# A change to a kernel

A Trainium2 kernel in raw Bass. Each change is traced through the code before it is run; then its result is given, and at the end why.

## The inputs

From the reference program:

~~~python
D_MODEL = 1024
BATCH = 1
SEQ = 512
DEPTH = 2
GRID_W = 64
CTX_LEN = 256
HEAD_DIM = 64
ROPE_THETA = 10000.0
EPS = 1e-6
Q_BLOCK = 128
A_Q_HEADS = 8
A_KV_HEADS = 2
A_WIDTH = A_Q_HEADS * HEAD_DIM
A_KV_WIDTH = A_KV_HEADS * HEAD_DIM
B_WIDTH = D_MODEL // 2
B_WINDOWS = (2, 4, 8, 16)
B_GROUPS = len(B_WINDOWS)
B_GROUP_W = B_WIDTH // B_GROUPS
EVEN_IN = A_WIDTH + 2 * A_KV_WIDTH + B_WIDTH
EVEN_MIX = A_WIDTH + B_WIDTH
C_Q_HEADS = 16
C_KV_HEADS = 4
C_WIDTH = C_Q_HEADS * HEAD_DIM
C_KV_WIDTH = C_KV_HEADS * HEAD_DIM
ODD_IN = C_WIDTH + 2 * C_KV_WIDTH
WINDOW = 128
N_SIDE = WINDOW // Q_BLOCK
BAND_BLOCKS = 2 * N_SIDE + 1
BAND_LEN = BAND_BLOCKS * Q_BLOCK
FFN_HIDDEN = int(math.ceil(8 * D_MODEL / 3 / 256)) * 256
N_EVEN = (DEPTH + 1) // 2
N_ODD = DEPTH // 2
NORM_EPS = 1e-6
A_HEADS = 8
A_NOPE = 64
A_ROPE = 32
A_KV_RANK = 128
A_V_DIM = 64
A_SCALE = (A_NOPE + A_ROPE) ** -0.5
IDX_HEADS = 8
IDX_DIM = 64
TOPK_MAX = 256
B_HEADS = 4
B_QK_DIM = 64
C_HEADS = 16
def setup_inputs(seed=0):
    out = dict(first_inputs(seed))
    for name, value in second_inputs(seed + 1).items():
        if name != "x":
            out[name + "_2"] = value
    return out
def setup_inputs(seed=0):
    import zlib
    import numpy as np
    out = dict(_drawn_inputs(seed))
    spreads = {}
    factors = {'g_pre_mix': 2.685,
     'we_q_gain': 8.0,
     'we_k_gain': 8.0,
     'wo_sink': 64.0,
     'norm_mix_2': 6.447,
     'norm_ffn_2': 6.014,
     'norm_final_2': 8.096,
     'ev_kv_gain_2': 8.0,
     'ev_lambda_2': 7.579,
     'ev_subln_2': 8.0,
     'od_cmp_pe_2': 4.639}
    for name, (base, spread) in spreads.items():
        noise = np.random.default_rng([zlib.crc32(name.encode()), seed]).standard_normal(out[name].shape)
        drawn = base * np.exp(spread * noise) if base else spread * noise
        out[name] = __import__('jax').numpy.asarray(drawn.astype(out[name].dtype))
    for name, factor in factors.items():
        out[name] = (out[name] * factor).astype(out[name].dtype)
    return out
~~~

## The kernel

This version passes the check below. Parts that the changes do not touch are left out, as marked.

~~~python
import math
from contextlib import ExitStack, contextmanager
import numpy as np
import concourse.bass as bass
from concourse import mybir
F32 = mybir.dt.float32
F32R = mybir.dt.float32r
BF16 = mybir.dt.bfloat16
ALU = mybir.AluOpType
ACT = mybir.ActivationFunctionType
AX = mybir.AxisListType
P = 128
D = 1024
DC = D // P
SEQ = 512
CTX = 256
TOK = SEQ + CTX
QT = SEQ // P
HD = 64
# ... lines 20 to 40 left out
    def __init__(self, eng, sem):
        self.eng, self.sem, self.n, self.i, self.per, self.base = eng, sem, 0, None, 0, 0
# ... lines 43 to 65 left out
        self.sems = {}
        self.counted = []
        self.slab_count = 0
        self.side_in = 0
# ... lines 70 to 77 left out
    def reserve(self, name, n):
        self.sem(name)
        if name not in self.counted:
            self.counted.append(name)
            self.total[name] = 1
        base = self.total[name]
        self.total[name] = base + n
        return base
# ... lines 86 to 90 left out
    def at(self, name, shape, dt, offset):
        return self.nc.alloc_sbuf_tensor_at(name, shape, dt, offset=self.base0 + offset)
# ... lines 93 to 95 left out
    def __init__(self, kit):
        self.kit = kit
        self.prev = self.next = None
        kit.stages.append(self)
    def sync(self, sp):
        pass
    def tensor(self, pe):
        pass
    def vector(self, dve, chain):
        pass
    def scalar(self, act, chain):
        pass
# ... lines 108 to 110 left out
    def __init__(self, kit):
        super().__init__(kit)
        kit.reserve("w_lo_ready", 2)
        kit.reserve("slab_mm", 2)
        kit.reserve("psum_free0", 1)
        kit.reserve("psum_free1", 1)
        kit.reserve("o_free", 2)
# ... lines 118 to 123 left out
    def __init__(self, kit, cols, shift, groups, hi, lo, twice=False):
        self.kit, self.cols, self.shift, self.groups, self.hi, self.lo, self.twice = kit, cols, shift, groups, hi, lo, twice
        self.T = groups[-1][1]
        self.shift_at = (SEQ, TOK + 2) if twice else (self.T,)
        self.b = {n: kit.reserve(n, c) for n, c in (("pre_hi", DC), ("pre_lo", DC), ("mean_ready", 1), ("r_ready", 1))}
# ... lines 129 to 146 left out
        at = slice(c, c + 1) if isinstance(c, int) else bass.ds(c, 1)
# ... lines 148 to 152 left out
        at = slice(c, c + 1) if isinstance(c, int) else bass.ds(c, 1)
# ... lines 154 to 163 left out
    def __init__(self, kit, w, cols_in, x_in, consts_in, rest_in, masks):
        super().__init__(kit)
        self.w, self.cols_in, self.x_in, self.consts_in, self.rest_in, self.masks = w, cols_in, x_in, consts_in, rest_in, masks
        for name in ("cols_in", "x_in", "consts_in", "rest_in", "silu_0", "silu_c", "mod_mm", "mod_row", "mod_turn", "mod_done", "x_sq", "x_acc"):
            kit.sem(name)
        for c in range(DC):
            kit.sem(f"mod_in{c}")
        self.pre = Pre(kit, kit.scale_mix[:, 0], kit.shift_mix[:, 0], X_CTX, kit.h_hi, kit.h_lo)
# ... lines 172 to 175 left out
        for dst, src in self.cols_in:
            sp.dma_start(dst, src).then_inc(k.sems["cols_in"], 16)
        chunk(0)
        for dst, src in self.x_in:
# ... lines 180 to 182 left out
        for dst, src in self.consts_in:
# ... lines 184 to 187 left out
        for dst, src in self.rest_in:
# ... lines 189 to 255 left out
def modulated(k, dve, l, name, groups):
    part = ("shift_mix", "scale_mix", "gate_mix", "shift_ffn", "scale_ffn", "gate_ffn").index(name)
    gain = (None, 0, 1, None, 2, 3)[part]
    dst = (k.shift_mix, k.scale_mix, k.gate_mix, k.shift_ffn, k.scale_ffn, k.gate_ffn)[part]
# ... lines 260 to 268 left out
class ModRows:
    def __init__(self, kit, w, first, count, per, groups, parts, gated=False):
        self.kit, self.w, self.first, self.per, self.groups, self.parts = kit, w, first, per, groups, parts
# ... lines 272 to 281 left out
    def load(self, act, m, i, e):
# ... lines 283 to 288 left out
    def sums(self, dve, m, i, e):
# ... lines 290 to 301 left out
    def finish(self, dve, chain):
        k = self.kit
        at = slice(self.first, self.first + self.turns * self.per)
# ... lines 305 to 309 left out
def spread_columns(pe, k, out, cols, g, width):
    n = P // g
    for i in range(width // P):
        for e in range(g):
            ins = pe.matmul(out[e * n:(e + 1) * n, i * P:(i + 1) * P], cols[:, i * g + e:i * g + e + 1].to_broadcast([P, n]), k.ident[:], start=True, stop=True)
    return ins
# ... lines 316 to 319 left out
def means(pe, k, bank, squares, T, start=True, stop=True):
    for g, (t0, t1) in enumerate(((0, SEQ), (SEQ, T))[:1 + (T > SEQ)]):
        ins = pe.matmul(k.ps[:, bank + g, 0:t1 - t0], k.ones[:], squares[:, t0:t1], start=start, stop=stop, skip_group_check=True)
    return ins
def inverse_root(act, chain, k, out, mean):
    chain.link(act.activation(out, mean, ACT.Ln, bias=k.eps[:, 0:1]))
    return act.activation(out, out, ACT.Exp, scale=-0.5)
class Gate(Stage):
    def __init__(self, kit, groups, cols, norm_cols, shift, hi, lo, twice=False):
        super().__init__(kit)
        self.groups, self.cols, self.T = groups, cols, groups[-1][1]
        kit.stages[-2].feed(self)
        self.b = {n: kit.reserve(n, c) for n, c in (("y_mean", 1), ("y_rstd", 1), ("gate_t", DC), ("gate_x", DC), ("sq_ready", DC), ("sq_used", DC - 1))}
        self.pre = Pre(kit, norm_cols, shift, groups, hi, lo, twice)
# ... lines 334 to 369 left out
    def __init__(self, kit, src, cols, dst):
        super().__init__(kit)
        self.src, self.cols, self.dst, self.T = src, cols, dst, SEQ
        kit.stages[-2].feed(self)
        self.b = {n: kit.reserve(n, 1) for n in ("y_mean", "y_rstd")}
    def scalar(self, act, chain):
        k, r = self.kit, flat(self.kit.ps[:, 6:8])[:, :self.T]
        act.wait_ge(k.sems["y_mean"], self.b["y_mean"] + 1)
        inverse_root(act, chain, k, r, r).then_inc(k.sems["y_rstd"], 1)
    def vector(self, dve, chain):
        k, b, T = self.kit, self.b, self.T
        r = flat(k.ps[:, 6:8])
        dve.wait_ge(k.sems["y_rstd"], b["y_rstd"] + 1)
        for c in range(DC):
            dve.scalar_tensor_tensor(self.dst[:, c], self.src[:, c, 0:T], self.cols[:, 0, c:c + 1], r[:, 0:T], ALU.mult, ALU.mult)
class Linear(Stage):
    def __init__(self, kit, w, hi, lo, groups, mode, dst=None, segs=None, rows=None, norm=None, post=None, tiles=None, close=False, latent=()):
        super().__init__(kit)
        self.rows, self.norm, self.post = rows, norm, post
# ... lines 389 to 392 left out
        self.w, self.hi, self.lo, self.mode, self.dst = w, hi, lo, mode, dst
# ... lines 394 to 403 left out
        self.b_lo = kit.reserve("w_lo_ready", M)
# ... lines 405 to 430 left out
    def square(self, act, m, e):
        k, T = self.kit, self.T
        act.activation(k.f_sq[:, e % 2, :T].unsqueeze(1), self.tile(m), ACT.Square, scale=D ** -0.5).then_inc(k.sems["sq_ready"], 1)
# ... lines 434 to 456 left out
    def sync(self, sp):
        k = self.kit
        def load(m, i, e):
# ... lines 460 to 470 left out
    def high(self, act, m, i, e):
        k, s = self.kit, self.slot(e)
        act.wait_ge(k.sems[f"raw_in{s}"], self.turn(i, e) * 16 + 16)
        act.wait_ge(k.sems["slab_mm"], m + (self.b_mm - 1))
        act.activation(k.w_hi[:, s, 0:self.KT * P], k.w_raw[:, s, 0:self.KT * P], ACT.Copy).then_inc(k.sems["w_hi_ready"], 1)
    def first_high(self, act):
        self.high(act, 0, 0, 0)
        self.high(act, 1, 0, 1)
    def empty(self, eng, scale, m, e, last=False):
        k, s, T = self.kit, self.slot(e), self.T
        eng.wait_ge(k.sems["slab_mm"], m + (self.b_mm + 1))
        dst, src = self.tile(m), self.main(s).unsqueeze(1)
        tokens = self.tokens
        if self.norm:
            r = k.n_r[:, :T].unsqueeze(1)
            if self.latent and m in self.latent:
                tokens, two = X_ONLY, lambda ap: ap.rearrange("p (a b) -> p a b", a=2)
                dst, src, r = dst[:, :, 0:SEQ], k.ps[:, 2 * s:2 * s + 2, 0:SEQ // 2], two(k.n_r[:, 0:SEQ])
# ... lines 489 to 526 left out
        k, rows = self.kit, self.rows
# ... lines 528 to 598 left out
    def low(self, pool, m, i, e):
        k, s = self.kit, self.slot(e)
        pool.wait_ge(k.sems["w_hi_ready"], m + (self.b_hi + 1))
        ins = pool.tensor_tensor(k.w_lo[:, s, 0:self.KT * P], k.w_raw[:, s, 0:self.KT * P], k.w_hi[:, s, 0:self.KT * P].bitcast(F32), ALU.subtract)
        ins.then_inc(k.sems["w_lo_ready"], 1)
# ... lines 604 to 621 left out
    def two(self, pe, order):
        k, left, begun, low = self.kit, [sum(1 for x in order if isinstance(x, tuple) and x[0] == e) for e in range(2)], set(), set()
# ... lines 624 to 652 left out
    def products(self, pe):
        k = self.kit
        def tile(m, i, e, parts=None, wait=lambda part, c: None):
# ... lines 656 to 659 left out
            for g, (t0, t1) in enumerate(self.columns(m) if self.latent else self.groups):
                low = g > 0
                for n, (part, c) in enumerate(parts):
                    w, h = ((k.w_hi, self.hi), (k.w_hi, self.lo), (k.w_lo, self.hi))[part]
                    if part == 2 and not low:
                        pe.wait_ge(k.sems["w_lo_ready"], m + (self.b_lo + 1))
                        low = True
# ... lines 667 to 677 left out
        if isinstance(a, Split):
            def wait(part, c):
                if c in a.chunks and part == 0:
                    pe.wait_ge(k.sems["split_hi"], a.b + a.chunks.index(c) + 1)
                if c in a.chunks and part == 1:
                    pe.wait_ge(k.sems["split_lo"], a.b_lo + a.chunks.index(c) + 1)
# ... lines 684 to 699 left out
        if a and a.post:
            def sums():
                pe.wait_ge(k.sems["sq_used"], a.b_sum + a.M)
                means(pe, k, 4, k.n_acc, self.T).then_inc(k.sems["mean_ready"], 1)
# ... lines 704 to 720 left out
    def vector(self, dve, chain):
# ... lines 722 to 724 left out
        if self.mode == "gated":
            r = self.like(k.n_r)
            gate, up = self.slot(0), self.slot(1)
# ... lines 728 to 760 left out
        for m0, m1, scale in self.segs:
# ... lines 762 to 782 left out
class Rope(Stage):
    def __init__(self, kit, t, m0, m1, rot, table, hi=None, lo=None, lo0=0, T=SEQ):
# ... lines 785 to 792 left out
    def turns(self, eng, body, chain=None, per=0):
# ... lines 794 to 800 left out
    def at(self, m, first=None):
        first = self.m0 if first is None else first
        return bass.ds(m + first, 1) if not isinstance(m, int) else slice(first + m, first + m + 1)
# ... lines 804 to 806 left out
    def tensor(self, pe):
        k = self.kit
        def body(m, e):
            self.before(pe, "rot_sum", self.b_a, m, 2)
            pe.matmul(k.ps[:, e % 2, :], self.rot, self.t[:, self.at(m), 0:SEQ], start=True, stop=True).then_inc(k.sems["rot_mm"], 1)
        self.turns(pe, body)
# ... lines 813 to 829 left out
    def vector(self, dve, chain):
        k, T = self.kit, self.T
        def low(m, e):
            dve.wait_ge(k.sems["rot_hi"], m + (self.b_h + 1))
            dve.tensor_tensor(self.lo[:, self.at(m, self.lo0), 0:T], k.rot_q[:, e % 2, 0:T].unsqueeze(1), self.hi[:, self.at(m), 0:T].bitcast(F32),
                              ALU.subtract).then_inc(k.sems["rot_done"], 1)
# ... lines 836 to 862 left out
class RopeBeside:
# ... lines 864 to 866 left out
        self.kit, self.linear, self.half, self.table, self.rot_c, self.swapped = kit, linear, half, table, rot_c, swapped
# ... lines 868 to 875 left out
    def at(self, s):
        for n, tile in enumerate(self.tiles):
            if tile["slab"] == s:
                return n
        return None
    def count(self, name, n):
        return self.kit.sems[name], self.b[name] + n
    def split_no(self, n):
        return sum("lo" in tile for tile in self.tiles[:n + 1])
    def bank(self, n):
        return self.kit.ps[:, self.BANKS[n % len(self.BANKS)], :]
# ... lines 887 to 901 left out
    def tensor(self, pe, m):
        pass
# ... lines 904 to 912 left out
        S = self.kit.sems
# ... lines 914 to 951 left out
    def __init__(self, kit, linear, half, table, rot_c, swapped, tiles, first_v, v_tok, keys):
        super().__init__(kit, linear, half, table, rot_c, swapped, tiles)
        self.first_v, self.v_tok, self.keys = first_v, v_tok, keys
        self.b_keys = kit.reserve("keys_moved", 2)
        self.b_turned, self.b_tok = kit.reserve("v_turned", 4), kit.reserve("v_tok_in", 4)
# ... lines 957 to 972 left out
    def scalar(self, act, chain, m):
        super().scalar(act, chain, m)
        if self.copy(m):
            g, a, b = self.copy(m)
            act.wait_ge(*self.count("rot_hi", 2))
            act.activation(self.keys[g][64 * b:64 * b + 64, a, 0, :], self.tiles[g]["hi"][64 * a:64 * a + 64, :].bitcast(F32), ACT.Copy)
# ... lines 979 to 1000 left out
class CompressBeside(RopeBeside):
    BANKS = (4, 5)
    GATES, MAIN, SMALL = slice(0, 192), slice(192, 320), slice(320, 384)
    SCORES, TURNED, OUT, PAIRS, FIRST = 2, 3, 6, 8, 12
# ... lines 1005 to 1048 left out
        k, S = self.kit, self.kit.sems
# ... lines 1050 to 1070 left out
        k, S = self.kit, self.kit.sems
# ... lines 1072 to 1124 left out
    def scalar(self, act, chain, m):
        super().scalar(act, chain, m)
        k, S = self.kit, self.kit.sems
# ... lines 1128 to 1140 left out
        if m in (10, 11):
# ... lines 1142 to 1145 left out
            act.activation(k.gel[:, :, 0:CMP_N], self.bank7(self.MAIN).rearrange("p (g n) -> p g n", n=32)[:, :, 0:CMP_N], ACT.Gelu_apprx_tanh,
                           bias=k.pe_term[:, kind:kind + 1]).then_inc(S["comp_gel"], 1)
# ... lines 1148 to 1153 left out
        k, S = self.kit, self.kit.sems
# ... lines 1155 to 1188 left out
class ModBeside:
    def __init__(self, kit, linear, w, turns, loads, others=(), last=False):
        self.kit, self.linear, self.w, self.turns, self.loads, self.others, self.last = kit, linear, w, turns, loads, others, last
        self.made = set()
        linear.attach(self)
        for name in ("wide_in0", "wide_in1", "wide_used", "wide_row", "wide_turn"):
            kit.sem(name)
    def tensor(self, pe, m):
        k, S, n = self.kit, self.kit.sems, self.turns.get(m)
        if n is not None and n not in self.made:
# ... lines 1199 to 1210 left out
        k, S = self.kit, self.kit.sems
# ... lines 1212 to 1223 left out
    def vector(self, dve, chain, m):
        pass
    def finish(self, dve, chain):
# ... lines 1227 to 1233 left out
class FrontBeside:
    N, VALUES, HALVES = 5, 5, ((0, 0), (1, 1), (0, 1))
    def __init__(self, kit, first, linear, wide, rot, table, hi, lo, v_tok, keys, loads):
        self.kit, self.linear, self.wide, self.rot, self.table, self.hi, self.lo, self.v_tok = kit, linear, wide, rot, table, hi, lo, v_tok
        self.first, self.keys, self.loads = first, keys, loads
        kit.sem("side_in")
# ... lines 1240 to 1244 left out
    def count(self, name, n):
        return self.kit.sems[name], self.b[name] + n
# ... lines 1247 to 1250 left out
    def at(self, n):
        return self.linear.order[n]
    def cols(self, n):
        return slice(12 * (n % 2), 12 * (n % 2) + 12)
    def sums(self, q=0, width=12):
        return self.kit.ps[:, 5, CTX + q:CTX + q + width]
    def spread(self):
        return flat(self.kit.ps[:, 4:6])[:, :TOK]
    def tensor(self, pe, m):
        k, S = self.kit, self.kit.sems
# ... lines 1261 to 1292 left out
        k, S = self.kit, self.kit.sems
# ... lines 1294 to 1333 left out
    def vector(self, dve, chain, m):
        k, S = self.kit, self.kit.sems
# ... lines 1336 to 1345 left out
        if 0 <= n < self.N:
            gain, r = k.qk_gain[:, 2:3] if n == 0 else k.qk_gain[:, 0:1], self.spread()
# ... lines 1348 to 1371 left out
class LatentBeside(RopeBeside):
    BANKS = (6, 7)
    PAIRS, ROUNDS, LATENT, NOPE, VALUES = 4 * QT, TOPK // 8, 6, 8, 22
    def __init__(self, kit, linear, half, table, rot_c, swapped, tiles, loaded, w_uk):
        super().__init__(kit, linear, half, table, rot_c, swapped, tiles)
        self.loaded, self.w_uk = loaded, w_uk
        self.b_uk = kit.dma_count("uk_in", 1)
        self.b2 = {name: kit.reserve(name, n) for name, n in (
            ("iw_turned", 1), ("iw_in", 1), ("idx_mm", self.PAIRS), ("idx_relu", self.PAIRS), ("idx_acc", self.PAIRS),
            ("ckv_sq", 1), ("ckv_mean", 1), ("ckv_r", 1), ("ckv_n", 1), ("ckv_turned", 1), ("ckv_tok", 1),
            ("lat_mm", 4), ("lat_in", 4), ("vb_turned", 4), ("vb_in", 4), ("lam_dots", 1), ("lam_exp", 1))}
# ... lines 1383 to 1390 left out
        k, S = self.kit, self.kit.sems
# ... lines 1392 to 1442 left out
        k, S = self.kit, self.kit.sems
# ... lines 1444 to 1468 left out
    def gpsimd(self, pool, m):
        if m == 2:
            pool.wait_ge(self.kit.sems["side_in"], self.loaded)
        super().gpsimd(pool, m)
    def vector(self, dve, chain, m):
        k, S = self.kit, self.kit.sems
        if m == 0:
            dve.wait_ge(S["side_in"], self.loaded)
# ... lines 1477 to 1532 left out
class Transposes(Stage):
    def __init__(self, kit, batches):
        super().__init__(kit)
        self.batches = batches
        self.b_t = kit.reserve("tp_ready", len(batches))
        self.b_f = kit.reserve("tp_free", len(batches))
        self.b_h = kit.reserve("tp_hi", sum(1 for b in batches if b[3]))
    def bank(self, n):
        return 2 + n % 4
# ... lines 1542 to 1550 left out
    def scalar(self, act, chain):
        k, h = self.kit, 0
        for n, (_, parts, _, high) in enumerate(self.batches):
            if high:
                act.wait_ge(k.sems["tp_ready"], self.b_t + n + 1)
                high(act, k.ps[0:parts, self.bank(n), :]).then_inc(k.sems["tp_hi"], 1)
    def vector(self, dve, chain):
        k, h = self.kit, 0
        for n, (_, parts, out, high) in enumerate(self.batches):
# ... lines 1560 to 1564 left out
            out(dve, k.ps[0:parts, self.bank(n), :]).then_inc(k.sems["tp_free"], 1)
class Attend(Stage):
    def __init__(self, kit, J, batches, scores, tiles, slots, pv, prepare, marks, finish, pt, spread=False, sink=None, unroll=False, queries=None, meanwhile=None):
        super().__init__(kit)
        self.pt, self.unroll, self.meanwhile = pt, unroll or J <= 2, meanwhile
# ... lines 1570 to 1573 left out
        self.J, self.batches, self.scores = J, batches, scores
        self.tiles, self.slots, self.pv, self.prepare, self.marks, self.finish = tiles, slots, pv, prepare, marks, finish
        self.spread, self.sink = spread, sink
# ... lines 1577 to 1586 left out
    def turns(self, eng, body, chain=None, per=0):
# ... lines 1588 to 1598 left out
    def steps(self, eng, unit, batch, chain=None, per=0):
# ... lines 1600 to 1626 left out
    def gpsimd(self, pool, chain):
# ... lines 1628 to 1638 left out
        def turn(j, last):
            for n in range(self.B):
# ... lines 1641 to 1644 left out
                if self.meanwhile:
                    pool.wait_ge(k.sems["q_staged"], self.b_q + 4 * self.B * self.J if last else (j + 1) * (4 * self.B) + (self.b_q + 4 * n + 4))
# ... lines 1647 to 1652 left out
    def tensor(self, pe):
        k, S = self.kit, self.kit.sems
        def qk(j, u):
# ... lines 1656 to 1658 left out
            self.scores(pe, self.sc(u, 1024 if self.wide else 512), j, a, qi).then_inc(S["scores_ready"], 1)
# ... lines 1660 to 1695 left out
    def vector(self, dve, chain):
        k, S = self.kit, self.kit.sems
# ... lines 1698 to 1706 left out
        def prepare(j, u):
# ... lines 1708 to 1730 left out
        def output(j, n, i):
            if i == self.Z:
                done = "spread_ready" if self.spread else "pv_ready"
                dve.wait_ge(S[done], self.gb(j, n, done, 1))
                self.finish(dve, chain, k.ps[:, 6 + n % 2, :], j, n).then_inc(S["o_free"], 1)
# ... lines 1736 to 1743 left out
    def scalar(self, act, chain):
        k, S = self.kit, self.kit.sems
# ... lines 1746 to 1754 left out
        def unit(j, u, there):
# ... lines 1756 to 1758 left out
            if tr and nt > na:
                s0 = self.slots(n, qi)
                act.wait_ge(S["tr_b"], self.gt(j, u, "tr_b", 1))
                act.activation(self.turned(n, a, s0 + na, s0 + nt, i), k.ps[:, 5, 0:(nt - na) * P].rearrange("p (t c) -> p t c", c=P), ACT.Copy).then_inc(S["pt_b"], 1)
# ... lines 1763 to 1768 left out
        def output(j, n, i):
            if i == self.Z - 1 and self.spread:
                act.wait_ge(S["pv_ready"], self.gb(j, n, "pv_ready", 1))
                act.wait_ge(S["o_free"], self.gb(j, n, "o_free"))
                act.activation(k.spread[:], k.ps[:, 6 + n % 2, 256:512], ACT.Copy).then_inc(S["spread_ready"], 1)
        exp(0, 0)
# ... lines 1775 to 1783 stand in the diff
            ("tr_a", 0 if one else self.N), ("pt_a", 0 if one else self.N), ("tr_b", self.N), ("pt_b", self.N),
            ("pv_ready", self.B), ("spread_ready", self.B if spread else 0), ("o_free", self.B),
            ("part_ready", self.B if adds else 0), ("part_used", self.B if adds else 0))}
    def count(self, name, n):
        return self.kit.sems[name], self.b[name] + n
# ... lines 1789 to 1793 left out
        at = 8 * (p // QT % 2) + 2 * (p % QT)
# ... lines 1795 to 1798 left out
    def bank(self, p, a):
        return 4 + (p % 2 if self.one else a)
    def out(self, b):
        return self.kit.ps[:, 6 + b % 2, :]
    def tensor(self, pe):
        k, S = self.kit, self.kit.sems
        def qk(p):
            self.scores(pe, self.slot(p), p // QT, p % QT).then_inc(S["scores_ready"], 1)
# ... lines 1807 to 1818 left out
        def output(b):
# ... lines 1820 to 1826 left out
            self.pv(pe, self.out(b), b).then_inc(S["pv_ready"], 1)
# ... lines 1828 to 1839 left out
    def vector(self, dve, chain):
        k, S = self.kit, self.kit.sems
# ... lines 1842 to 1844 left out
        def take(b):
            dve.wait_ge(*self.count("spread_ready" if self.spread else "pv_ready", b + 1))
            if self.adds and b >= 2:
                dve.wait_ge(*self.count("part_used", b - 1))
            self.finish(dve, self.out(b), b).then_inc(S["o_free"], 1)
# ... lines 1850 to 1854 left out
        for p in range(self.N + 1):
            if p < self.N:
                dve.wait_ge(*self.count("probs_ready", p + 1))
                chain.link(dve.reciprocal(self.rinv(p), k.rowsum[:, p % 2, :]))
                self.prepare(dve, chain, self.rinv(p), self.probs(p), p // QT, p % QT).then_inc(S["prepared"], 1)
# ... lines 1860 to 1868 left out
    def scalar(self, act, chain):
        k, S = self.kit, self.kit.sems
        def exp(p):
            act.wait_ge(*self.count("neg_max", p + 1))
            for a in range(2):
                ins = act.activation(self.probs(p)[:, a], self.slot(p)[:, a], ACT.Exp, bias=k.nm[:, 2 * (p % 2) + a, 0:1], accum_out=k.rowsum[:, p % 2, a:a + 1])
            ins.then_inc(S["probs_ready"], 1)
        def spread(b):
            act.wait_ge(*self.count("pv_ready", b + 1))
# ... lines 1878 to 1883 stand in the diff
                exp(p + 1)
            n = p - 1
            if self.spread and n >= 3 and n % 2 == 1:
                spread((n - 3) // 2)
            if n >= 0:
                act.wait_ge(*self.count("tr_b", n + 1))
                act.activation(self.turned(n, 0 if self.one else 1), k.ps[:, self.bank(n, 1), 0:(n % QT + 1) * P].rearrange("p (t c) -> p t c", c=P), ACT.Copy).then_inc(S["pt_b"], 1)
        if self.spread:
            spread(self.B - 1)
    def gpsimd(self, pool, chain):
        if not self.adds:
            return
        for b in range(self.B):
            pool.wait_ge(*self.count("part_ready", b + 1))
            self.adds(pool, b).then_inc(self.kit.sems["part_used"], 1)
class Load(Stage):
    def __init__(self, kit, loads, wait=True):
        super().__init__(kit)
        self.wait = wait
        self.loads = loads
        self.b = kit.side_in
        kit.side_in += 16 * len(loads)
        kit.sem("side_in")
    def scalar(self, act, chain):
        for dst, src in self.loads:
            act.dma_start(dst, src).then_inc(self.kit.sems["side_in"], 16)
        if self.wait:
            act.wait_ge(self.kit.sems["side_in"], self.b + 16 * len(self.loads))
class Scale(Stage):
    def __init__(self, kit, steps):
        super().__init__(kit)
        self.steps = steps
    def vector(self, dve, chain):
        self.steps(dve, chain)
class HeadNorm(Stage):
    def __init__(self, kit, tiles, n, T):
        super().__init__(kit)
        self.tiles, self.n, self.T, self.g = tiles, n, T, P // n
        self.block = kit.block2[:, 0:P:HD] if n == HD else kit.ones[:, 0:1]
        c = len(tiles)
        self.b = {s: kit.reserve(s, m) for s, m in (("hn_sq", c), ("hn_sum", c), ("hn_std", 1), ("hn_rstd", 1), ("hn_spread", c), ("hn_done", c))}
    def col(self, i, q):
        at = (i * (self.T // P) + q) * self.g
        return slice(at, at + self.g)
    def scalar(self, act, chain):
        k, S, T = self.kit, self.kit.sems, self.T
        for i, (t, _) in enumerate(self.tiles):
            if i >= 2:
                act.wait_ge(S["hn_sum"], self.b["hn_sum"] + i - 1)
            act.activation(k.hn_sq[:, i % 2, :T], t, ACT.Square).then_inc(S["hn_sq"], 1)
        act.wait_ge(S["hn_sum"], self.b["hn_sum"] + len(self.tiles))
        n = self.col(len(self.tiles), 0).start
        act.activation(k.hn_col[:, 0:n], k.ps[:, 0, 0:n], ACT.Sqrt, bias=k.eps[:, 0:1], scale=1.0 / self.n).then_inc(S["hn_std"], 1)
    def tensor(self, pe):
        k, S, T = self.kit, self.kit.sems, self.T
        for i in range(len(self.tiles)):
            pe.wait_ge(S["hn_sq"], self.b["hn_sq"] + i + 1)
            for q in range(T // P):
                ins = pe.matmul(k.ps[:, 0, self.col(i, q)], k.hn_sq[:, i % 2, q * P:(q + 1) * P], self.block, start=True, stop=True)
            ins.then_inc(S["hn_sum"], 1)
        pe.wait_ge(S["hn_rstd"], self.b["hn_rstd"] + 1)
        for i in range(len(self.tiles)):
            if i >= 2:
                pe.wait_ge(S["hn_done"], self.b["hn_done"] + i - 1)
            spread_columns(pe, k, self.spread(i), k.hn_rcol[:, self.col(i, 0).start:self.col(i + 1, 0).start], self.g, T).then_inc(S["hn_spread"], 1)
    def spread(self, i):
        return flat(self.kit.ps[:, 2 + 2 * (i % 2):4 + 2 * (i % 2)])
    def vector(self, dve, chain):
        k, S, T = self.kit, self.kit.sems, self.T
        n = self.col(len(self.tiles), 0).start
        dve.wait_ge(S["hn_std"], self.b["hn_std"] + 1)
        dve.reciprocal(k.hn_rcol[:, 0:n], k.hn_col[:, 0:n]).then_inc(S["hn_rstd"], 1)
        for i, (t, gain) in enumerate(self.tiles):
            dve.wait_ge(S["hn_spread"], self.b["hn_spread"] + i + 1)
            dve.scalar_tensor_tensor(t, t, gain, self.spread(i)[:, :T], ALU.mult, ALU.mult).then_inc(S["hn_done"], 1)
class Products(Stage):
    def __init__(self, kit, jobs):
        super().__init__(kit)
        self.jobs = jobs
        self.b_m = kit.reserve("job_mm", len(jobs))
        self.b_f = kit.reserve("job_free", len(jobs))
        self.b_h = kit.reserve("job_hi", sum(1 for j in jobs if j[2]))
    def tensor(self, pe):
        k, S = self.kit, self.kit.sems
        for n, (mms, out, high) in enumerate(self.jobs):
# ... lines 1969 to 1972 left out
            last.then_inc(S["job_mm"], 1)
    def scalar(self, act, chain):
        k, S = self.kit, self.kit.sems
        for n, (_, out, high) in enumerate(self.jobs):
            if high:
                act.wait_ge(S["job_mm"], self.b_m + n + 1)
                high(act, k.ps[:, 2 * (n % 2):2 * (n % 2) + 2]).then_inc(S["job_hi"], 1)
    def vector(self, dve, chain):
        k, S, h = self.kit, self.kit.sems, 0
        for n, (_, out, high) in enumerate(self.jobs):
            dve.wait_ge(S["job_mm"], self.b_m + n + 1)
# ... lines 1984 to 1987 left out
def window_means(k, u, loads):
    def part(pool, chain, g, n):
        if g == 0 and n == 0:
            pool.wait_ge(k.sems["side_in"], loads)
# ... lines 1992 to 1998 left out
        src, step, at = 0, 1, 0
        while step < w:
            dst = 1 + at % 2
# ... lines 2002 to 2008 left out
class Split(Stage):
    def __init__(self, kit, tiles, in_place=False, chunks=()):
        super().__init__(kit)
        self.chunks = list(chunks)
        self.tiles, self.in_place = tiles, in_place
        self.b = kit.reserve("split_hi", len(tiles))
        self.b_lo = kit.reserve("split_lo", len(tiles))
    def scalar(self, act, chain):
        k, S = self.kit, self.kit.sems
        for n, (src, hi, lo) in enumerate(self.tiles):
            if n == 1 and self.next:
                self.next.first_high(act)
            if n >= 2 and self.in_place:
                act.wait_ge(S["split_lo"], self.b_lo + n - 1)
            if self.in_place:
                chain.link(act.activation(k.split_t[:, n % 2, :], src, ACT.Copy))
                src = k.split_t[:, n % 2, :]
            act.activation(hi, src, ACT.Copy).then_inc(S["split_hi"], 1)
    def gpsimd(self, pool, chain):
        if self.next:
            self.next.first_low(pool)
    def vector(self, dve, chain):
        k, S = self.kit, self.kit.sems
# ... lines 2032 to 2037 stand in the diff
        self.out, self.src = out, src
        kit.sem("stored")
    def scalar(self, act, chain):
        act.dma_start(self.out, self.src).then_inc(self.kit.sems["stored"], 16)
        act.wait_ge(self.kit.sems["stored"], 16)
class Step(Stage):
    def __init__(self, kit, act_part):
        super().__init__(kit)
        self.act_part = act_part
    def scalar(self, act, chain):
        self.act_part(act, chain)
def memory(kit):
    H, A, Y, TMP, W, C = 24576, 73984, 123136, 147712, 160000, 184576
    k, at = kit, kit.at
# ... lines 2052 to 2054 left out
    k.ha = (at("ha_hi", [P, DC, SEQ], F32R, H), at("ha_lo", [P, DC, SEQ], F32R, H + 16384))
# ... lines 2056 to 2074 left out
    k.qkv2, k.qkv2_hi = at("qkv2", [P, 26, SEQ], F32, A), at("qkv2_hi", [P, 26, SEQ], F32R, A)
# ... lines 2076 to 2080 left out
    k.pt_one = at("pt_one", [P, 2, 1, 4, 256], F32, H + 12288)
    k.parts = at("parts", [P, 2, 256], F32, H + 28672)
    k.spread = at("spread", [P, 256], F32, H + 30720)
# ... lines 2084 to 2088 left out
    k.hn_sq = at("hn_sq", [P, 2, TOK], F32, H)
# ... lines 2090 to 2096 left out
    k.w_pool = at("w_pool", [P, 4, P], F32, A + 77184)
    k.v_tok0 = at("v_tok0", [P, 6, P], F32, A + 79232)
    k.lo_1 = at("lo_1", [P, 8, SEQ], F32R, A + 36864)
    k.lo_k1 = at("lo_k1", [P, 2, TOK], F32R, A + 53248)
    k.v_tok = at("v_tok", [P, 6, 256], F32, A + 75776)
    k.lo_2 = at("lo_2", [P, 8, SEQ], F32R, A + 53248)
    k.qlat = at("qlat", [P, 8, SEQ], F32, H + 32768)
# ... lines 2104 to 2110 stand in the diff
    k.swapped2 = at("swapped2", [P, 2, SEQ], F32, A + 77824)
    k.rot_c1 = at("rot_c1", [P, 2, SEQ], F32, A + 65536)
    k.hi_k1 = at("hi_k1", [P, 2, TOK], F32R, A + 59392)
    k.rot_c3 = at("rot_c3", [P, 2, SEQ], F32, A + 67584)
    k.vs_tok = at("vs_tok", [P, QT, 256], F32, A + 71680)
    k.vw_tok = at("vw_tok", [P, QT, 256], F32, A + 75776)
# ... lines 2117 to 2126 left out
    k.ident, k.ones, k.rot_a, k.rot_b, k.block2 = (small(n, [P, P]) for n in ("ident", "ones", "rot_a", "rot_b", "block2"))
# ... lines 2128 to 2132 left out
    k.hn_col, k.hn_rcol = small("hn_col", [P, 64]), small("hn_rcol", [P, 64])
    k.eps = small("eps", [P, 1])
# ... lines 2135 to 2145 left out
    k.kv_gain, k.subln = small("kv_gain", [P, 1]), small("subln", [P, 2])
# ... lines 2147 to 2151 left out
    k.c_c = at("c_c", [P, D], F32, c[0])
    k.c_s, k.c_pt = at("c_s", [P, 2, 256], F32, c[0]), at("c_pt", [64, SEQ], F32, c[0] + 2048)
    k.chosen = small("chosen", [P, QT, SEQ], BF16)
    k.o_t = at("o_t", [P, 8, SEQ], F32, c[0])
# ... lines 2156 to 2161 stand in the diff
    k.w_uk = at("w_uk", [P, 4, P], F32, c[0] + 14336)
    k.wide_ring, k.mean = at("wide_ring", [P, 2, 16 * P], F32, c[0]), at("mean", [P, 4, TOK], F32, c[0])
    k.inv_cnt = k.mean
    k.mod_row = small("mod_row", [P, 2, 2, D])
# ... lines 2166 to 2179 left out
def split_out(k, h, chunk, cols, scale=None):
    T, (h_hi, h_lo) = cols, h
    s = scale if scale is not None else 1.0
    def high(act, psum):
        return act.activation(h_hi[:, chunk, T[0]:T[1]], psum, ACT.Copy, scale=s)
    def low(dve, psum):
        hi = h_hi[:, chunk, T[0]:T[1]].bitcast(F32)
        if scale is None:
            return dve.tensor_tensor(h_lo[:, chunk, T[0]:T[1]], psum, hi, ALU.subtract)
        return dve.scalar_tensor_tensor(h_lo[:, chunk, T[0]:T[1]], psum, scale, hi, ALU.mult, ALU.subtract)
    return high, low
def plan(k, d):
# ... lines 2192 to 2203 left out
    def rows(first, count, per, groups, parts, gated=False):
# ... lines 2205 to 2227 left out
    def pair_pv(v, terms, pt, units):
        def pv(pe, o, j, n):
# ... lines 2230 to 2237 left out
    def times_spread(dst):
        def finish(dve, chain, o, j, n):
# ... lines 2240 to 2245 left out
    in_ha = lambda c: (k.ha[0][:, c, :], k.ha[1][:, c, :])
# ... lines 2247 to 2271 left out
    def pool_job(g):
        def mms(pe, ps):
            for i, (t0, t1) in enumerate(X_CTX):
                yield pe.matmul(ps[:, i, 0:t1 - t0], k.w_pool[:, g, :], k.mean[:, g, t0:t1], start=True, stop=True)
        high, low = split_out(k, (k.h_hi, k.h_lo), 4 + g, (0, TOK), k.pool_scale[:, g:g + 1])
# ... lines 2277 to 2317 left out
    Load(k, [(k.table[:, 0], d["table64"]), (k.table[:, 1], d["table32"])], wait=False)
# ... lines 2319 to 2363 left out
    def prepare_diff(dve, chain, rinv, probs, j, qi):
        chain.mark(dve.tensor_tensor(k.rg[:, qi % 2, 0:1], rinv[:, 1:2], k.lam_s[:, 5:6], ALU.mult))
        chain.link(dve.tensor_scalar(probs[:, 0], probs[:, 0], rinv[:, 0:1], None, ALU.mult))
        return dve.scalar_tensor_tensor(probs[:, 1], probs[:, 1], k.rg[:, qi % 2, 0:1], probs[:, 0], ALU.mult, ALU.add)
    def diff_pv(pe, o, b):
        j, n = b // 2, b % 2
        for i, (slot, t, c0, c1) in enumerate(causal_terms(n)):
# ... lines 2371 to 2384 stand in the diff
    ffn(2, X_ONLY, k.hb, pre, post=odd)
    od_in = Linear(k, d["od_in"], *k.ha, X_ONLY, "copy", k.qkv2, [(0, 5, 1.0), (5, 9, HD ** -0.5), (9, 21, 1.0)], norm=odd, tiles=OD_TILES, close=True)
    keys_at = ((12, 8), (13, 9), (16, 10), (17, 11))
    CompressBeside(k, od_in, 32, k.table[:, 0], k.rot_c3, k.table[:, 1],
                   [{"slab": m} for m in range(2)]
                   + [{"slab": 5 + n, "hi": k.qkv2_hi[:, hi, :], "lo": k.lo_3[:, lo, :]} for n, (hi, lo) in enumerate(keys_at)]
                   + [{"slab": 9 + m, "plain": k.qkv2[:, m, :], "hi": k.q_hi[:, m, :], "lo": k.lo_3[:, m, :]} for m in range(8)],
# ... lines 2392 to 2413 left out
    def add_part(pool, b):
        kind, grp, j = turns3[b // 2]
        dst = k.o_t[:, 4 * grp + j, 256 * (b % 2):256 * (b % 2) + 256]
        return pool.tensor_tensor(dst, dst, k.parts[:, b % 2, :], ALU.add)
    PairAttend(k, len(turns3), scores3, pv3, gated, lambda dve, o, b: dve.tensor_tensor(k.parts[:, b % 2, :], o[:, 0:256], k.spread[:], ALU.mult),
               k.pt_pair, spread=True, adds=add_part)
    Split(k, [(k.o_t[:, m, :], *in_ha(m)) for m in range(8)], chunks=range(8))
    pre = Pre(k, k.gains2[:, 3], None, X_ONLY, *k.hb)
    Linear(k, d["od_out"], *k.ha, X_ONLY, "add", k.x, post=pre)
# ... lines 2423 to 2436 stand in the diff
        memory(k)
        k.ps = ctx.enter_context(nc.psum_tensor("ps", [P, 8, 512], F32))
        plan(k, d)
        names = ("pe", "act", "dve", "pool")
        done = {n: k.sem("met_" + n) for n in names}
# ... lines 2442 to 2596 left out
~~~

## The check

Each version is built for the chip and then run in the instruction-level simulator with its race detector on. The run must end, and the outputs must be finite and agree with the reference within bounds. A version can fail by a data race, a semaphore race, a deadlock, NaN or inf, wrong values, a read of memory that it has not written, or a refusal by the build. The simulator fills memory that was never written with NaN and refuses most reads of bytes that still belong to an earlier tile.

## Change 1, to the kernel above

~~~diff
--- before.py
+++ after.py
@@ -1775,9 +1775,11 @@
         exp(0, 1)
         self.steps(act, unit, output)
 class PairAttend(Stage):
-    def __init__(self, kit, J, scores, pv, prepare, finish, pt, one=False, spread=False, adds=None):
+    def __init__(self, kit, J, scores, pv, prepare, finish, pt, one=False, spread=False, adds=None, load=None):
         super().__init__(kit)
-        self.spread = spread
+        self.spread, self.load = spread, load
+        if load:
+            kit.side_in += 16
         self.J, self.N, self.B, self.scores, self.pv, self.prepare, self.finish, self.pt, self.one, self.adds = J, J * QT, J * 2, scores, pv, prepare, finish, pt, one, adds
         self.b = {s: kit.reserve(s, c) for s, c in (
             ("scores_ready", self.N), ("neg_max", self.N), ("probs_ready", self.N), ("prepared", self.N),
@@ -1878,6 +1880,8 @@
             if b >= 1:
                 act.wait_ge(*self.count("o_free", b))
             act.activation(k.spread[:], self.out(b)[:, 256:512], ACT.Copy).then_inc(S["spread_ready"], 1)
+        if self.load:
+            act.dma_start(*self.load).then_inc(S["side_in"], 16)
         exp(0)
         for p in range(self.N + 1):
             if p + 1 < self.N:
@@ -2032,6 +2036,86 @@
         for n, (src, hi, lo) in enumerate(self.tiles):
             dve.wait_ge(S["split_hi"], self.b + n + 1)
             dve.tensor_tensor(lo, k.split_t[:, n % 2, :] if self.in_place else src, hi.bitcast(F32), ALU.subtract).then_inc(S["split_lo"], 1)
+class HeadsOut(Split):
+    SUMS, OUT = 1, 4
+    def __init__(self, kit, up, w_in, normed, gain, loads):
+        super().__init__(kit, up + normed, chunks=range(len(up) + len(normed)))
+        self.up, self.w_in, self.normed, self.gain, self.loads = up, w_in, normed, gain, loads
+        kit.side_in += 16 * len(loads)
+        c = len(normed)
+        self.b_up = kit.reserve("job_mm", len(up))
+        self.h = {s: kit.reserve(s, m) for s, m in (("hn_sq", c), ("hn_sum", c), ("hn_std", 1), ("hn_rstd", 1), ("hn_spread", c), ("hn_done", c))}
+    def count(self, name, n):
+        return self.kit.sems[name], self.h[name] + n
+    def bank(self, i):
+        return self.kit.ps[:, self.OUT + i, :]
+    def sums(self, i):
+        return self.kit.ps[:, self.SUMS, i * QT:(i + 1) * QT]
+    def tensor(self, pe):
+        k, S = self.kit, self.kit.sems
+        def up(c):
+            for h in (2 * c, 2 * c + 1):
+                ins = pe.matmul(self.bank(c)[64 * (h % 2):64 * (h % 2) + 64, :], k.w_uv[:, h, :], self.up[c][0][:, h % 2, :], start=True, stop=True)
+            ins.then_inc(S["job_mm"], 1)
+        def square_sums(i):
+            pe.wait_ge(*self.count("hn_sq", i + 1))
+            for q in range(QT):
+                ins = pe.matmul(self.sums(i)[:, q:q + 1], k.out_sq[:, i % 2, q * P:(q + 1) * P], k.ones[:, 0:1], start=True, stop=True)
+            ins.then_inc(S["hn_sum"], 1)
+        pe.wait_ge(S["side_in"], self.w_in)
+        for i in range(3):
+            up(i)
+            square_sums(i)
+        square_sums(3)
+        up(3)
+        pe.wait_ge(*self.count("hn_rstd", 1))
+        for i in range(4):
+            pe.wait_ge(S["split_lo"], self.b_lo + i + 1)
+            spread_columns(pe, k, self.bank(i), k.hn_rcol[:, i * QT:(i + 1) * QT], 1, SEQ).then_inc(S["hn_spread"], 1)
+    def scalar(self, act, chain):
+        k, S = self.kit, self.kit.sems
+        def square(i):
+            if i >= 2:
+                act.wait_ge(*self.count("hn_sum", i - 1))
+            act.activation(k.out_sq[:, i % 2, :], self.normed[i][0], ACT.Square).then_inc(S["hn_sq"], 1)
+        def up_high(c):
+            act.wait_ge(S["job_mm"], self.b_up + c + 1)
+            act.activation(self.up[c][1], self.bank(c), ACT.Copy).then_inc(S["split_hi"], 1)
+        square(0)
+        square(1)
+        up_high(0)
+        square(2)
+        up_high(1)
+        square(3)
+        act.wait_ge(*self.count("hn_sum", 4))
+        act.activation(k.hn_col[:, 0:4 * QT], k.ps[:, self.SUMS, 0:4 * QT], ACT.Sqrt, bias=k.eps[:, 0:1], scale=1.0 / P).then_inc(S["hn_std"], 1)
+        up_high(2)
+        up_high(3)
+        for dst, src in self.loads:
+            act.dma_start(dst, src).then_inc(S["side_in"], 16)
+        self.next.first_high(act)
+        for i in range(4):
+            act.wait_ge(*self.count("hn_done", i + 1))
+            act.activation(self.normed[i][1], self.normed[i][0], ACT.Copy).then_inc(S["split_hi"], 1)
+    def vector(self, dve, chain):
+        k, S = self.kit, self.kit.sems
+        def low(n, src, tile):
+            dve.wait_ge(S["split_hi"], self.b + n + 1)
+            dve.tensor_tensor(tile[2], src, tile[1].bitcast(F32), ALU.subtract).then_inc(S["split_lo"], 1)
+        def norm(i):
+            dve.wait_ge(*self.count("hn_spread", i + 1))
+            dve.scalar_tensor_tensor(self.normed[i][0], self.normed[i][0], self.gain, self.bank(i), ALU.mult, ALU.mult).then_inc(S["hn_done"], 1)
+        low(0, self.bank(0), self.up[0])
+        low(1, self.bank(1), self.up[1])
+        dve.wait_ge(*self.count("hn_std", 1))
+        dve.reciprocal(k.hn_rcol[:, 0:4 * QT], k.hn_col[:, 0:4 * QT]).then_inc(S["hn_rstd"], 1)
+        low(2, self.bank(2), self.up[2])
+        low(3, self.bank(3), self.up[3])
+        norm(0)
+        for i in range(4):
+            if i < 3:
+                norm(i + 1)
+            low(4 + i, self.normed[i][0], self.normed[i])
 class Store(Stage):
     def __init__(self, kit, out, src):
         super().__init__(kit)
@@ -2104,7 +2188,6 @@
     k.iscore = at("iscore", [P, QT, SEQ], F32, A + 69632)
     k.ckv_tok = at("ckv_tok", [P, QT, P], F32, A + 2 * 4 * SEQ)
     k.ckv_s = at("ckv_s", [P, SEQ], F32, A + 3 * 4 * SEQ)
-    k.w_uv = at("w_uv", [P, 8, HD], F32, A + 53248)
     k.lo_3 = at("lo_3", [P, 12, SEQ], F32R, A + 43008)
     k.qs = at("qs", [P, 2, SEQ], F32R, A + 67584)
     k.swapped1 = at("swapped1", [P, 2, SEQ], F32, A + 71680)
@@ -2156,6 +2239,8 @@
     k.keys = [at(f"keys{n}", [P, 2, 2, TOK], F32R, o) for n, o in enumerate((c[0] + 4096, W + 8192))]
     k.o_1 = [at(f"o_1{n}", [P, 1, SEQ], F32, o + 2048 * n) for n, o in enumerate((c[0], c[0], A + 67584, A + 67584, *[c[0] - 4096] * 4))]
     k.w1k, k.w1v = (at(n, [P, CMP_LEN // 2, P], F32, c[0] + o) for n, o in (("w1k", 0), ("w1v", 8192)))
+    k.w_uv = at("w_uv", [P, 8, HD], F32, c[0])
+    k.out_sq = at("out_sq", [P, 2, SEQ], F32, c[0] + 8192)
     k.rel = at("rel", [P, 2, 2, SEQ], F32, c[0])
     k.rot_c2 = at("rot_c2", [P, 2, SEQ], F32, c[0] + 8192)
     k.ckv_sq = at("ckv_sq", [P, SEQ], F32, c[0] + 12288)
@@ -2371,14 +2456,10 @@
             ins = pe.matmul(o[:, c0:c1], k.qkv2[:, 22 + j, t * P:(t + 1) * P], k.pt_one[:, b % 2, 0, slot, c0:c1], start=(i == 0), stop=True, skip_group_check=True)
         return ins
     PairAttend(k, 4, lambda pe, s, j, qi: paired_scores(pe, s, qi, k.qkv2_hi[:, 14 + j, :], k.lo_2[:, j, :], k.qkv2_hi[:, 18 + j, :], k.lo_2[:, 4 + j, :]),
-               diff_pv, prepare_diff, lambda dve, o, b: dve.tensor_copy(k.qkv2[:, 14 + b // 2, 256 * (b % 2):256 * (b % 2) + 256], o[:, 0:256]), k.pt_one, one=True)
-    Load(k, [(k.w_uv[:], d["w_uv"])], wait=False)
-    uv_in = k.side_in
-    HeadNorm(k, [(k.qkv2[:, 14 + m, :], k.subln[:, 1:2]) for m in range(4)], P, SEQ)
-    Products(k, [uv_job(k, c, uv_in) for c in range(4)])
-    Load(k, [(k.w1k[:], d["w1k"]), (k.w1v[:], d["w1v"])], wait=False)
+               diff_pv, prepare_diff, lambda dve, o, b: dve.tensor_copy(k.qkv2[:, 14 + b // 2, 256 * (b % 2):256 * (b % 2) + 256], o[:, 0:256]), k.pt_one, one=True, load=(k.w_uv[:], d["w_uv"]))
+    HeadsOut(k, [(k.qkv2[:, 4 + 2 * c:6 + 2 * c, :], *in_ha(c)) for c in range(4)], k.side_in,
+             [(k.qkv2[:, 14 + m, :], *in_ha(4 + m)) for m in range(4)], k.subln[:, 1:2], [(k.w1k[:], d["w1k"]), (k.w1v[:], d["w1v"])])
     w1_in = k.side_in
-    Split(k, [(k.qkv2[:, 14 + m, :], *in_ha(4 + m)) for m in range(4)], chunks=range(4, 8))
     pre = Pre(k, k.gains2[:, 2], None, X_ONLY, *k.hb)
     Linear(k, d["ev_out"], *k.ha, X_ONLY, "add", k.x, post=pre)
     odd = Pre(k, k.gains2[:, 1], None, X_ONLY, *k.ha)
@@ -2423,14 +2504,6 @@
     ffn(3, X_ONLY, k.hb, pre)
     Norm(k, k.x, k.gains2[:, 4], k.final)
     Store(k, d["out"], k.final[:])
-def uv_job(k, c, w_in):
-    def mms(pe, ps):
-        pe.wait_ge(k.sems["side_in"], w_in)
-        for h in (2 * c, 2 * c + 1):
-            rows = slice(64 * (h % 2), 64 * (h % 2) + 64)
-            yield pe.matmul(ps[rows, 0, :], k.w_uv[:, h, :], k.qkv2[:, 4 + h, :], start=True, stop=True)
-    high, low = split_out(k, k.ha, c, (0, SEQ))
-    return mms, lambda dve, chain, ps: low(dve, ps[:, 0, :]), lambda act, ps: high(act, ps[:, 0, :])
 def build(nc, d):
     with ExitStack() as ctx:
         k = Kit(nc, ctx)
~~~

### Trace

1. Hunks in order.
 - `PairAttend.__init__`: new `load`; `kit.side_in += 16`.
 - `PairAttend.scalar`: one `act.dma_start(*self.load)` before `exp(0)`, incrementing `side_in` by 16.
 - New class `HeadsOut(Split)`: PSUM bank 1 (sums) and banks 4 to 7 (products, then spreads); semaphores `job_mm`, `hn_*`, `split_hi`, `split_lo`, `side_in`; buffers `w_uv`, `out_sq`, `hn_col`, `hn_rcol`, `qkv2` slabs 4 to 11 and 14 to 17, `ha`.
 - `memory`: `w_uv` leaves `A + 53248` for `c[0]`; `out_sq` is new at `c[0] + 8192`.
 - `plan`: two `Load`s, `HeadNorm`, `Products` and the four-tile `Split` give way to `load=` and one `HeadsOut`. `uv_job` is deleted.

2. `side_in` counting. `PairAttend(... load=...)` adds 16 in its constructor. The arguments of `HeadsOut(...)` are evaluated next, so `k.side_in` passed as `w_in` includes `w_uv`. The constructor then adds 32, and `w1_in = k.side_in` follows. Could the two w1 DMAs help satisfy `pe.wait_ge(S["side_in"], self.w_in)`? They are issued after `up_high(3)`, which waits for `job_mm` base + 4, and that comes after the PE wait. `w_in` is the total of all loads counted so far, so nothing partial satisfies it. This matches the Trainium skill's DMA page, which warns against two in-flight DMAs filling one another's count.

3. Place of `w_uv`. Its size is 8 × 64 × 4 = 2048 bytes, at c[0] to c[0]+2048. The old place `A + 53248` is also `lo_2` (8 × 2048 bytes), which the differential `PairAttend` reads as `k.lo_2[:, j, :]`, so an early load needed another place. Who else holds c[0] then? By the printed names: `o_1`, `keys`, `wide_ring`, `mean`, `mod_row` (earlier); `rel`, `rot_c2`, `ckv_sq`, `w_uk` (work beside the latent projection); `o_t`, `w1k`, `w1v` (later). The printed operands of this `PairAttend` include `qkv2`, `lo_2`, `pt_one`, `rg`, `lam_s`, `nm`, `rowsum`, `rinv`. The body of `probs` and the previous `PairAttend` call are left out, so no clash can be shown here.

4. Is there a meeting of engines before `HeadsOut`? `square(0)` reads `qkv2[:, 14, :]`, which DVE wrote through `finish`, with no wait of its own. `build` holds `met_pe`, `met_act`, `met_dve`, `met_pool`; its loop is left out. The removed stages give evidence: `Split.scalar` reads its `src` with no wait even at n = 0, and its sources are written by GpSimd in the stage before (`o_t`, after `PairAttend`). `HeadNorm.scalar` likewise read slab 17 with nothing tying it to the last `finish`. Such code needs a meeting before the stage, and `HeadsOut` occupies the same position after `PairAttend` as the `o_t` `Split` does. The exact loop stays unseen; the printed structure supports the order.

5. `ha` against `pt_one`. `pt_one` lies at H+12288 to H+20480. That is `ha_hi` chunks 6, 7 and `ha_lo` chunks 0, 1. Low 0 writes `ha_lo[0]` after `split_hi`, hence after `job_mm` of `up(0)`, which PE issues after its last `diff_pv` product. The Trainium skill's TensorE page has matmuls start and complete in program order, so those reads are over. The sources are slabs at A and above, while `ha` ends at H+32768 = 57344 < 73984. No overlap.

6. PE and ACT order, by hand.
 - PE: up 0, sums 0 (needs `hn_sq` 1), up 1, sums 1, up 2, sums 2, sums 3, up 3, wait `hn_rstd`, spreads.
 - ACT: square 0, square 1, `up_high(0)` (`job_mm` 1), square 2 (`hn_sum` 1), `up_high(1)`, square 3 (`hn_sum` 2), wait `hn_sum` 4, Sqrt, `up_high(2)`, `up_high(3)`, loads, `first_high`, then copies on `hn_done`.
 - DVE: low 0, low 1, wait `hn_std`, reciprocal, low 2, low 3, norm 0, then norm 1, low 4, norm 2, low 5, norm 3, low 6, low 7.
 ACT reaches Sqrt without waiting on DVE; DVE needs only `split_hi` 1 and 2 before it; PE's spread 0 needs `hn_rstd` and `split_lo` 1. No cycle. `out_sq` slot i % 2 is reused for square 2 after `hn_sum` 1 and for square 3 after `hn_sum` 2: right.

7. PSUM banks. Bank 4+c: `up(c)` writes; `up_high(c)` reads after `job_mm`; `low(c)` reads after `split_hi` c+1; the spread writes after `split_lo` c+1; `norm(c)` reads after `hn_spread` c+1. Each handover has a semaphore, so no two engines share the bank at once. Bank 1: four single-column products per tile, each with `start=True`; the cleared bits harm nothing because no group accumulates. ACT reads it after `hn_sum` 4. The two `up` products land on partitions 0-63 and 64-127, different quadrants. The DVE instructions take at most one PSUM tensor each, which is legal.

8. Do later `Linear` matmuls write banks 4 to 7 too early? PE issues them after the spreads. `first_high` prepares turns 0 and 1; `latent` code uses banks `2 * s` onwards, so slots 0 and 1 imply banks 0 to 3. Bank 1 was last read by Sqrt, which precedes `hn_std`, then `hn_rstd`, on which PE waited. A later slot on banks 4 up would follow a finished first tile, which needs `split_lo` for all eight chunks, and DVE does low 7 after norm 3 has read bank 7. Closed, apart from the left-out `slot` body.

9. Values. `up[c][0][:, h % 2, :]` with slabs 4+2c and 5+2c equals the former `qkv2[:, 4 + h, :]`. Sums: column i·4+q, 128 rows against `ones[:, 0:1]`, scale 1/P, the old `HeadNorm` with n = P. The spread uses g = 1 and four columns, giving [128, 512]. `subln[:, 1:2]` is unchanged. Chunks 0 to 3 are up, 4 to 7 normed, and both `split_hi` and `split_lo` rise in that order, which `Linear`'s `a.chunks.index(c) + 1` expects with `range(8)`.

10. Same-engine DVE reads. `low(4 + i)` reads what `norm(i)` wrote. It waits `split_hi` 5+i, which ACT gives after waiting `hn_done` i+1, so completion is covered by a semaphore. `norm(i)` overwrites the slab after ACT's square, which comes before `hn_std`.

11. The w1 loads overwrite `w_uv` (c[0]) and `out_sq` (c[0]+8192, inside `w1v`). ACT has by then passed `hn_sum` 4 and `job_mm` 4, so every reader is done. `gpsimd` is inherited from `Split` and runs `first_low`; ACT runs `first_high` for it before waiting on `hn_done`. Reserved counts: `split_*` 8, `job_mm` 4, `hn_*` 4/4/1/1/4/4, matching the increments issued.

12. Weighing: no fault appears. The riskiest new access is the early DMA into c[0] during `PairAttend`, with readers closed by `pe.wait_ge(S["side_in"], self.w_in)` and the overwrite by `act.wait_ge(S["job_mm"], self.b_up + c + 1)` at c = 3. The remaining doubt is the unseen tenants of c[0]. The forecast is that the version passes.

Verdict before the run: it passes the check (chance of passing: 83 in 100).

### Result

The version passed the check. It also gave the right result on a Trainium2 chip.

## Why change 1 passed

A near version failed with a data race:

~~~text
RaceCondition: Single-core race (core 0)
WRITE(ha_hi_52) without proper synchronization with prior op READ(hn_sq_90) which is PE instruction #10187, but this WRITE is only synchronized with PE instructions through #10186.
Prior Instruction I-8579 :  PE Matmult wait:S[hn_sq]>=2 out=[dt.float32@ps_set+512:[[4096, 128], [1, 1]]] in=[dt.float32@ones_122_set:[[128, 128], [1, 1]], dt.float32@hn_sq_90_set:[[1536, 128], [1, 128]]] start_tensor_calc=True stop_tensor_calc=True tile_size=(128, 128) tile_position=(0, 0) 
[cut]
~~~

From that version to this one:

~~~diff
--- before.py
+++ after.py
@@ -2061,5 +2061,5 @@
             pe.wait_ge(*self.count("hn_sq", i + 1))
             for q in range(QT):
-                ins = pe.matmul(self.sums(i)[:, q:q + 1], k.hn_sq[:, i % 2, q * P:(q + 1) * P], k.ones[:, 0:1], start=True, stop=True)
+                ins = pe.matmul(self.sums(i)[:, q:q + 1], k.out_sq[:, i % 2, q * P:(q + 1) * P], k.ones[:, 0:1], start=True, stop=True)
             ins.then_inc(S["hn_sum"], 1)
         pe.wait_ge(S["side_in"], self.w_in)
@@ -2078,5 +2078,5 @@
             if i >= 2:
                 act.wait_ge(*self.count("hn_sum", i - 1))
-            act.activation(k.hn_sq[:, i % 2, :SEQ], self.normed[i][0], ACT.Square).then_inc(S["hn_sq"], 1)
+            act.activation(k.out_sq[:, i % 2, :], self.normed[i][0], ACT.Square).then_inc(S["hn_sq"], 1)
         def up_high(c):
             act.wait_ge(S["job_mm"], self.b_up + c + 1)
@@ -2241,4 +2241,5 @@
     k.w1k, k.w1v = (at(n, [P, CMP_LEN // 2, P], F32, c[0] + o) for n, o in (("w1k", 0), ("w1v", 8192)))
     k.w_uv = at("w_uv", [P, 8, HD], F32, c[0])
+    k.out_sq = at("out_sq", [P, 2, SEQ], F32, c[0] + 8192)
     k.rel = at("rel", [P, 2, 2, SEQ], F32, c[0])
     k.rot_c2 = at("rot_c2", [P, 2, SEQ], F32, c[0] + 8192)
~~~

The easiest place to break was the buffer for the squares, because this stage writes `ha` while PE is still reading the squares.

The passing code keeps the squares in `k.out_sq = at("out_sq", [P, 2, SEQ], F32, c[0] + 8192)`. No `ha` tile lies there, and the w1v load reaches those bytes only after ACT has waited for all four `hn_sum`.

The near version used `hn_sq` at `H`, where `ha_hi` also starts. Slot 0 (2048 of its 3072 bytes are used) covers exactly `ha_hi` chunk 0. The message's read writes `ps_set+512`, which is bank 1, column 0, and it reads `hn_sq` with no offset, so it is the first product of `square_sums(0)`. PE issues `up(0)` just before it, so #10186 is likely the last product of `up(0)`.

The message names the tensor written, `ha_hi_52`, but the part shown does not name the writing instruction. It is likely `up_high(0)`, whose `act.wait_ge(S["job_mm"], self.b_up + c + 1)` covers PE only through `up(0)`. `square(2)` would then have overwritten chunk 0 in turn (not run).

The rule comes from the message: a write must be ordered after the earlier read of the same bytes. `job_mm` does not cover the later sums.

The trace in hindsight. The forecast was right. Step 11, with the slot reuse in step 6, closes the squares' own buffer. Step 5 compared `ha` with `pt_one`, but no step says that squares left at `H` would have met `ha_hi`, which is the risk the near run showed; step 12 ranked the early DMA into c[0] first instead. Steps 3, 4 and 8 rested on left-out lines: the c[0] tenants, the meeting loop and the `slot` body. The pass settles for the simulator that the early load hits no live tenant, that the stage's first reads are ordered and that `Linear`'s banks do not collide. The chip run gave the right result but does not prove those orders.

To carry over. When stages are fused so that outputs are written while an earlier step's scratch is still being read, compare the byte ranges of scratch and outputs, and check that the semaphore guarding the write covers the scratch's last read.
